# A change to a kernel

A Trainium2 kernel in raw Bass. Each change is traced through the code before it is run; then its result is given, and at the end why.

## The inputs

From the reference program:

~~~python
D_MODEL = 1024
BATCH = 1
SEQ = 1024
DEPTH = 1
MLA_HEADS = 8
MLA_NOPE = 64
MLA_ROPE = 32
MLA_V = 64
MLA_Q_RANK = 256
MLA_KV_RANK = 128
ROPE_THETA = 10000.0
DIFF_HEADS = 4
DIFF_HEAD_DIM = 64
DIFF_V = 2 * DIFF_HEAD_DIM
T5_BUCKETS = 32
T5_MAX_DIST = 128
N_EXPERTS = 32
TOP_K = 4
D_EXPERT = 1024
SWIGLU_LIMIT = 7.0
SWIGLU_ALPHA = 1.702
Q_BLOCK = 128
EXPERT_BLOCK = 128
NORM_EPS = 1e-5
NEG_INF = -1e30
OFF_KV = MLA_Q_RANK
OFF_DQ = OFF_KV + MLA_KV_RANK + MLA_ROPE
OFF_DK = OFF_DQ + DIFF_HEADS * 2 * DIFF_HEAD_DIM
OFF_DV = OFF_DK + DIFF_HEADS * 2 * DIFF_HEAD_DIM
OFF_GATE = OFF_DV + DIFF_HEADS * DIFF_V
IN_TOTAL = OFF_GATE + 2 * D_MODEL
IN_SPLITS = (OFF_KV, OFF_DQ, OFF_DK, OFF_DV, OFF_GATE)
kernel_name = "hybrid_mla_diffattn_t5_moe"
_drawn_inputs = setup_inputs
def setup_inputs(seed: int = 0) -> dict:
    key = jax.random.key(seed)
    ks = jax.random.split(key, 24)
    f32 = jnp.float32
    def nrm(k, shape, scale):
        return jax.random.normal(k, shape, f32) * scale
    mla_q_out = MLA_HEADS * (MLA_NOPE + MLA_ROPE)
    mla_kv_out = MLA_HEADS * (MLA_NOPE + MLA_V)
    x = jax.random.normal(ks[0], (BATCH, SEQ, D_MODEL), f32)
    offset = jax.random.randint(ks[1], (BATCH, 1), 0, 4096, dtype=jnp.int32)
    positions = (offset + jnp.arange(SEQ, dtype=jnp.int32)[None, :]).astype(jnp.int32)
    return {
        "x": x,
        "positions": positions,
        "norm_mix": 1.0 + nrm(ks[2], (DEPTH, D_MODEL), 0.02),
        "w_in": nrm(ks[3], (DEPTH, D_MODEL, IN_TOTAL), D_MODEL ** -0.5),
        "mla_q_norm": 1.0 + nrm(ks[4], (DEPTH, MLA_Q_RANK), 0.02),
        "w_q_b": nrm(ks[5], (DEPTH, MLA_Q_RANK, mla_q_out), MLA_Q_RANK ** -0.5),
        "mla_kv_norm": 1.0 + nrm(ks[6], (DEPTH, MLA_KV_RANK), 0.02),
        "w_kv_b": nrm(ks[7], (DEPTH, MLA_KV_RANK, mla_kv_out), MLA_KV_RANK ** -0.5),
        "diff_lambda": nrm(ks[8], (DEPTH, 4, DIFF_HEAD_DIM), 0.1),
        "diff_subln": 1.0 + nrm(ks[9], (DEPTH, DIFF_V), 0.02),
        "rel_bias": nrm(ks[10], (T5_BUCKETS, DIFF_HEADS), 0.5),
        "w_up_mla": nrm(ks[11], (DEPTH, MLA_HEADS * MLA_V, D_MODEL), (MLA_HEADS * MLA_V) ** -0.5),
        "w_up_diff": nrm(ks[12], (DEPTH, DIFF_HEADS * DIFF_V, D_MODEL), (DIFF_HEADS * DIFF_V) ** -0.5),
        "w_out": nrm(ks[13], (DEPTH, D_MODEL, D_MODEL), D_MODEL ** -0.5),
        "norm_ffn": 1.0 + nrm(ks[14], (DEPTH, D_MODEL), 0.02),
        "w_router": nrm(ks[15], (DEPTH, D_MODEL, N_EXPERTS), D_MODEL ** -0.5),
        "b_router": nrm(ks[16], (DEPTH, N_EXPERTS), 0.01),
        "w1": nrm(ks[17], (DEPTH, N_EXPERTS, D_MODEL, 2 * D_EXPERT), D_MODEL ** -0.5),
        "b1": nrm(ks[18], (DEPTH, N_EXPERTS, 2 * D_EXPERT), 0.02),
        "w2": nrm(ks[19], (DEPTH, N_EXPERTS, D_EXPERT, D_MODEL), D_EXPERT ** -0.5),
        "b2": nrm(ks[20], (DEPTH, N_EXPERTS, D_MODEL), 0.02),
        "norm_final": 1.0 + nrm(ks[21], (D_MODEL,), 0.02),
    }
def setup_inputs(seed=0):
    import zlib
    import numpy as np
    out = dict(_drawn_inputs(seed))
    spreads = {}
    factors = {'mla_q_norm': 4.626,
     'mla_kv_norm': 4.683,
     'b1': 16.43,
     'b2': 18.856,
     'norm_final': 20.755,
     'diff_subln': 16.491,
     'b_router': 3.928,
     'norm_ffn': 4.101}
    for name, (base, spread) in spreads.items():
        noise = np.random.default_rng([zlib.crc32(name.encode()), seed]).standard_normal(out[name].shape)
        drawn = base * np.exp(spread * noise) if base else spread * noise
        out[name] = __import__('jax').numpy.asarray(drawn.astype(out[name].dtype))
    for name, factor in factors.items():
        out[name] = (out[name] * factor).astype(out[name].dtype)
    return out
~~~

## The kernel

This version passes the check below. Parts that the changes do not touch are left out, as marked.

~~~python
from contextlib import ExitStack
import numpy as np
import concourse.bass as bass
from concourse import mybir
F32 = mybir.dt.float32
I32 = mybir.dt.int32
U32 = mybir.dt.uint32
ALU = mybir.AluOpType
ACT = mybir.ActivationFunctionType
AX = mybir.AxisListType.X
P = 128
SEQ = 1024
D = 1024
KT = D // P
TT = SEQ // P
HALF = 512
EPS = 1e-5
NEG = -1e30
MLA_HEADS, NOPE, ROPE, MLA_V = 8, 64, 32, 64
Q_RANK, KV_RANK = 256, 128
HEAD_QK = NOPE + ROPE
DIFF_HEADS, DIFF_DIM, DIFF_V = 4, 64, 128
# ... lines 23 to 30 left out
OFF_DV = OFF_DK + DIFF_HEADS * 2 * DIFF_DIM
OFF_GATE = OFF_DV + DIFF_HEADS * DIFF_V
EXPERTS, TOP_K, D_EXP = 32, 4, 1024
FT = D_EXP // P
LIMIT, ALPHA = 7.0, 1.702
JOB = 256
JH = JOB // P
MID = 192
LIST = SEQ
EXTRA_JOBS = SEQ * TOP_K // JOB
JOBS = EXPERTS + EXTRA_JOBS
TK = TT * TOP_K
# ... lines 43 to 45 left out
HT = 0
Y_MLA = 8192
Y_DIFF = 12288
R = 16384
# ... lines 50 to 61 left out
Y_T, MERGED, W_MERGE, GATE_T = R, 0, R + 8192, R + 14336
W_OUT, X_RES, H2, H2_T, X2 = R + 8192, 8192, 12288, 14336, R + 16384
W_ROUTER, B_ROUTER, LOGITS = 40960, 41216, 41248
CHOSEN, GATES, WEIGHTED = 41504, 42528, 42784
PICKED, MEMBER, EARLIER, PLACE, EXPERT_ROW, ENTRY, FILL, TRI, B_IN, ZERO = (
    43008, 44032, 44288, 44576, 44832, 45280, 45344, 45856, 46880, 49952)
ORDER = 10240
# ... lines 69 to 86 left out
        self.x, self.positions, self.norm_mix, self.w_in = a["x"], a["positions"], a["norm_mix"], a["w_in"]
        self.mla_q_norm, self.w_q_b, self.mla_kv_norm, self.w_kv_b = a["mla_q_norm"], a["w_q_b"], a["mla_kv_norm"], a["w_kv_b"]
        self.diff_lambda, self.diff_subln, self.rel_bias = a["diff_lambda"], a["diff_subln"], a["rel_bias"]
        self.w_up_mla, self.w_up_diff, self.w_out = a["w_up_mla"], a["w_up_diff"], a["w_out"]
# ... lines 91 to 95 left out
class Since:
    def __init__(self, sem, count):
        self.sem, self.count = sem, count
class Chain:
    def __init__(self, eng, sem, base=0):
        self.eng, self.sem, self.n = eng, sem, base
# ... lines 102 to 105 left out
def segments(g, scope, which):
    sizes = [b - a for a, b in zip(SEGMENTS, SEGMENTS[1:] + (ARENA,))]
    for n in which:
        g.arena[n] = scope.enter_context(g.nc.sbuf_tensor(f"arena{n}_{g.generation}", [P, sizes[n]], F32))
    g.generation += 1
def parts(g, scope, n, rows=8):
    g.parts = [scope.enter_context(g.nc.sbuf_tensor(f"parts{s}_{g.generation}", [P, rows * SEQ], mybir.dt.float32r)) for s in range(n)]
    g.generation += 1
def setup(nc, ctx):
    g = Core(nc)
    g.generation = 0
    g.sb = lambda name, shape, dt=F32: ctx.enter_context(nc.sbuf_tensor(name, shape, dt))
    g.sem = lambda name: ctx.enter_context(nc.semaphore(name))
    g.banks = ctx.enter_context(nc.psum_tensor("banks", [P, 8 * HALF], F32))
    g.ident = g.sb("ident", [P, P])
    g.ones = g.sb("ones", [P, P])
    g.flip = g.sb("flip", [P, P])
    g.before = g.sb("before", [P, P])
# ... lines 124 to 127 left out
    g.gain_sub = g.sb("gain_sub", [P, 2])
# ... lines 129 to 134 left out
    g.best, g.best_at = g.sb("best", [P, 8 * TT]), g.sb("best_at", [P, 8 * TT], U32)
    g.total = g.sb("total", [P, 1], I32)
    g.job_expert, g.job_place, g.job_count = (g.sb(n, [P, JOBS + 2], I32) for n in ("job_expert", "job_place", "job_count"))
    g.entries, g.rows = g.sb("entries", [P, (JOBS + 2) * 2 * JH]), g.sb("rows", [P, 2 * JH], I32)
    g.w_in = [g.sem(f"w_in{s}") for s in range(RING_SLOTS)]
# ... lines 140 to 146 stand in the diff
    g.w_pair, g.w_out_in = g.sem("w_pair"), [g.sem(f"w_out_in{c}") for c in range(2)]
    g.ent_in, g.gathered, g.rows_known = g.sem("entries_in"), g.sem("gathered"), g.sem("rows_known")
    g.carried = g.sem("carried")
    g.row_ids = g.sb("row_ids", [P, TT], I32)
    g.listed, g.zeros, g.acc_out = g.sem("listed"), g.sem("zeros"), g.sem("acc_out")
    return g
def at(g, off, n):
    for tensor, start in zip(g.arena, SEGMENTS):
        if start <= off and off + n <= start + tensor.shape[1]:
            return tensor[:, off - start:off - start + n]
    raise ValueError("a region lies across segments of the arena")
def tiled(g, off, a, n):
    return at(g, off, a * n).rearrange("p (a n) -> p a n", a=a)
def bank(g, b, n=1):
    return g.banks[:, b * HALF:(b + n) * HALF]
DV_EARLY = 3
def stage_front(g, io):
    nc = g.nc
    x_in = g.x_in = [g.sem(f"x_in{s}") for s in range(TT // 2)]
    gains_in, turned, ht_ready = (g.sem(n) for n in ("gains_in", "turned", "ht_ready"))
# ... lines 167 to 169 left out
    ht = tiled(g, HT, KT, SEQ)
    xs, hs, junk = tiled(g, X_IN, TT, D), tiled(g, H_N, 2, D), tiled(g, V_MLA, 2, D)
# ... lines 172 to 175 left out
        g.sem(n) for n in ("projected", "lat_out", "lat_sq", "lat_sum", "lat_root", "lat_done"))
    row_made, row_out, row_moved, row_flipped, bias_made, bias_masked = (
        g.sem(n) for n in ("row_made", "row_out", "row_moved", "row_flipped", "bias_made", "bias_masked"))
# ... lines 179 to 181 left out
        g.sem(n) for n in ("value_made", "value_out", "angles", "trig", "latent_steps"))
# ... lines 183 to 199 left out
    toeplitz = nc.dram_tensor("bias_by_distance", (DIFF_HEADS, 384), F32).ap()
    with nc.Block() as block:
        @block.sync
        def _(sp):
            for t in range(TT):
                sp.dma_start(xs[:, t, :], io.x[0, t * P:(t + 1) * P, :]).then_inc(x_in[t // 2], 16)
            for m, col in enumerate((0, P, OFF_KV)):
                sp.dma_start(wst[:, m], w_v[:, :, col:col + P]).then_inc(w_ready[m], 16)
            half = ROPE // 2
            for to, col, n in ((0, OFF_KR, ROPE), (ROPE, OFF_KR + half, half), (ROPE + half, OFF_KR, half)):
                sp.dma_start(wst[:, 3, :, to:to + n], w_v[:, :, col:col + n]).then_inc(w_ready[3], 16)
# ... lines 211 to 217 left out
            for h in range(DIFF_HEADS):
                src = bass.AP(tensor=toeplitz.tensor, offset=h * 384, ap=[[1, P], [1, 256]])
                sp.dma_start(shifted[:, h, :], src).then_inc(row_moved, 16)
            sp.wait_ge(row_moved, 16 + 16 * DIFF_HEADS)
        @block.gpsimd
        def _(pool):
# ... lines 224 to 233 left out
            for out, src in ((pos_i, io.positions.partition_broadcast(P)), (rows[:, :], io.rope_rows),
# ... lines 235 to 237 left out
                pool.dma_start(out, src).then_inc(rows_in, 16)
            for gain, src in ((g.gain_q, io.mla_q_norm), (g.gain_kv, io.mla_kv_norm), (g.gain_sub, io.diff_subln), (g.gain_ffn, io.norm_ffn)):
                pool.dma_start(gain[:, 0:src.shape[1] // P], src.rearrange("a (k p) -> (a p) k", p=P)).then_inc(rows_in, 16)
# ... lines 241 to 247 left out
        def _(act):
            act.dma_start(g.gain_mix[:, :], io.norm_mix.rearrange("a (k p) -> (a p) k", p=P)).then_inc(gains_in, 16)
            act.wait_ge(filled, 6)
            for t in range(TT):
# ... lines 252 to 254 left out
                nc.scalar.activation(root8[:, t:t + 1], total[:, t:t + 1], ACT.Sqrt,
                                     scale=1.0 / D, bias=g.eps[:, 0:1]).then_inc(norm_known, 1)
# ... lines 257 to 332 left out
        def _(dve):
# ... lines 334 to 352 left out
            part1 = 6.28125
            part2 = round((turn - part1) * 2 ** 21) / 2 ** 21
# ... lines 355 to 364 left out
            def argument(quarter, out):
                chain.step(nc.vector.tensor_scalar(turns_i, angle, 1.0 / turn, quarter, ALU.mult, ALU.add))
                chain.step(nc.vector.tensor_copy(turns, turns_i))
                src = angle
                for part in (part1, part2, part3):
                    chain.step(nc.vector.scalar_tensor_tensor(out=out, in0=turns, scalar=-float(part), in1=src, op0=ALU.mult, op1=ALU.add))
                    src = out
# ... lines 372 to 448 left out
def make_pair_biases(g, dve):
    nc, v = g.nc, general_views(g)
    dve.wait_ge(g.general_dma, GENERAL_IN)
    first = Chain(dve, g.general_steps)
# ... lines 453 to 475 left out
        for to, step, col, n in ((0, NOPE, 0, NOPE), (2 * NOPE, ROPE, NOPE, ROPE),
                                 (2 * NOPE + 2 * ROPE, ROPE, NOPE + half, half),
                                 (2 * NOPE + 2 * ROPE + half, ROPE, NOPE, half)):
# ... lines 479 to 491 left out
        for first in (0, 3) if p == MLA_HEADS // 2 - 1 else (0,):
# ... lines 493 to 510 left out
        g.sem(n) for n in ("side_made", "side_taken", "q_rotated", "rot_steps"))
# ... lines 512 to 514 left out
    g.w_head = [g.sem(f"diff_w_head{n}") for n in range(3)]
    UNITS = 2 * TT
    mask = tiled(g, MASK_TILE, 2, SEQ)
    ht = tiled(g, HT, KT, SEQ)
# ... lines 519 to 776 left out
def stage_diff(g, io):
# ... lines 778 to 785 left out
    ht = tiled(g, HT, KT, SEQ)
    part = [g.parts[0][:, n * SEQ:(n + 1) * SEQ] for n in range(10)]
    q_c, k_c, k_low = part[0:2], [part[2:4], part[4:6]], [part[6:8], part[8:10]]
    first, second = slice(0, DIFF_DIM), slice(DIFF_DIM, P)
# ... lines 790 to 794 left out
    with nc.Block() as block:
# ... lines 796 to 816 left out
        def _(pe):
            def attend(general):
# ... lines 819 to 830 left out
                def score(u, c):
# ... lines 832 to 836 left out
                    cols = slice(i * P, (i + 1) * P)
# ... lines 838 to 887 left out
        def _(dve):
# ... lines 889 to 898 left out
            def attend(general):
                end, late_before = key_range(general)
                ahead, fill, done = unit_plan(general)
                def low(n):
                    h, kind, c = unit_of(n, general)
                    cols, src = slice(c * HALF, (c + 1) * HALF), unit_bank(n, general)
                    dve.wait_ge(hi_made, n + 1)
                    if kind == KEY:
                        k0, k1 = k_c[h % 2]
                        nc.vector.tensor_tensor(k_low[h % 2][0][first, cols], src[first], k0[first, cols], ALU.subtract)
                        nc.vector.tensor_tensor(k_low[h % 2][1][second, cols], src[second], k1[second, cols], ALU.subtract).then_inc(lo_made, 1)
                    else:
                        nc.vector.scalar_tensor_tensor(out=q_c[0][second, cols], in0=src[first], scalar=DIFF_SCALE, in1=q_c[0][first, cols],
                                                       op0=ALU.mult, op1=ALU.subtract)
                        nc.vector.scalar_tensor_tensor(out=q_c[1][first, cols], in0=src[second], scalar=DIFF_SCALE, in1=q_c[1][second, cols],
                                                       op0=ALU.mult, op1=ALU.subtract).then_inc(lo_made, 1)
                def row_max(u):
                    h, i = divmod(u, TT)
                    keys, near = (end(i) + 1) * P, 0 if general else max(0, i - 1) * P
                    for c in range(2):
# ... lines 919 to 921 left out
                        if general:
                            dve.wait_ge(g.general_dma, DIFF_BIASES_IN + 16 * (u + 1))
                            nc.vector.tensor_tensor(sc, sc, pair_bias[:, i % 2, :], ALU.add).then_inc(biased, 1)
                        else:
                            nc.vector.tensor_tensor(sc[:, near:keys], sc[:, near:keys],
                                                    bias_t[:, h, 2 * P - (keys - near):2 * P], ALU.add).then_inc(biased, 1)
                        dve.wait_ge(biased, s + 1)
                        nc.vector.reduce_max(neg_max[:, s % HALVES:s % HALVES + 1], sc[:, 0:keys], AX, negate=True).then_inc(max_known, 1)
                def combine(u):
# ... lines 931 to 938 left out
                    nc.vector.scalar_tensor_tensor(out=prob[:, s, 0:keys], in0=prob[:, s + 1, 0:keys], scalar=share[:, i:i + 1],
                                                   in1=prob[:, s, 0:keys], op0=ALU.mult, op1=ALU.add).then_inc(combined, 1)
# ... lines 941 to 971 left out
        def _(act):
            nc.scalar.activation(g.lam[:, 2:4], g.lam[:, 0:2], ACT.Exp).then_inc(lam_steps, 1)
            def attend(general):
                end, late_before = key_range(general)
                ahead, fill, done = unit_plan(general)
                def high(n):
                    h, kind, c = unit_of(n, general)
                    cols, src = slice(c * HALF, (c + 1) * HALF), unit_bank(n, general)
                    act.wait_ge(projected, n + 1)
                    if kind == KEY:
                        k0, k1 = k_c[h % 2]
                        for out, rows in ((k0[first, cols], first), (k0[second, cols], first), (k1[second, cols], second), (k1[first, cols], second)):
                            last = nc.scalar.activation(out, src[rows], ACT.Copy)
                    else:
                        for c0, rows in ((0, first), (1, second)):
                            last = nc.scalar.activation(q_c[c0][rows, cols], src[rows], ACT.Copy, scale=DIFF_SCALE)
                    last.then_inc(hi_made, 1)
# ... lines 989 to 996 left out
                def square(u):
                    h, i = divmod(u, TT)
# ... lines 999 to 1002 left out
                def copy_early(u):
                    keys = min(HALF, (end(u % TT) + 1) * P)
                    act.wait_ge(turned0, u + 1)
                    nc.scalar.activation(prob_t[:, u % 2, 0:keys], bank(g, 4)[:, 0:keys], ACT.Copy).then_inc(pt_act, 1)
                for n in range(ahead):
                    high(n)
                exp(0)
                for u in range(DIFF_STEPS):
                    if u + 1 < DIFF_STEPS:
                        exp(u + 1, (0,))
                    for n in done[u][0]:
                        high(n)
# ... lines 1015 to 1017 left out
                    for n in done[u][1]:
                        high(n)
                    if u >= 2:
                        square(u - 2)
                square(DIFF_STEPS - 2)
# ... lines 1023 to 1129 stand in the diff
            yv = at(g, Y_DIFF, TT * HALF).rearrange("p (a n) -> p a n", n=DIFF_V)
# ... lines 1131 to 1168 stand in the diff
    v.earlier = tiled(g, EARLIER, TT + 1, EXPERTS)
    v.gates = tiled(g, GATES, TT, EXPERTS)
    v.expert_row = at(g, EXPERT_ROW, EXPERTS)
    v.tri = tiled(g, TRI, EXPERTS, EXPERTS)
    v.job_no = at(g, EXPERT_ROW + 352, EXTRA_JOBS).bitcast(I32)
    v.x2 = tiled(g, X2, TT, D)
    return v
def to_lists(g, io, pool, t):
    dest_i, entry = at(g, EXPERT_ROW + 192, TK).bitcast(I32), at(g, ENTRY, 2 * TK)
    for n in range(t * TOP_K, (t + 1) * TOP_K):
        pool.indirect_dma_start(out=io.lists, out_offset=bass.IndirectOffsetOnAxis(ap=dest_i[:, n:n + 1], axis=0),
                                in_=entry[:, 2 * n:2 * n + 2], in_offset=None,
                                bounds_check=EXPERTS * LIST - 1, oob_is_err=True).then_inc(g.listed, 16)
def stage_out(g, io):
    nc = g.nc
    w_out_in, x_in = g.w_out_in, [g.sem(f"x_res{s}") for s in range(2)]
    router_in = g.sem("router_in")
    h2_out = [g.sem(f"h2_out{s}") for s in range(2)]
    ids, fill_out, shifted, exps, ranked, placed, data_ready, chain_s = (
        g.sem("route_" + n) for n in ("ids", "fill_out", "shifted", "exps", "ranked", "placed", "data_ready", "chain"))
    made, added, squared, rooted, normed, turned, h2t_ready, scored, biased, chosen = (
        g.sem("out_" + n) for n in ("made", "added", "squared", "rooted", "normed", "turned", "h2t_ready", "scored", "biased", "chosen"))
    counted, gates_turned, gates_out, bias_made, based = (
# ... lines 1192 to 1197 stand in the diff
    b_r = at(g, B_ROUTER, EXPERTS)
    logits = tiled(g, LOGITS, TT, EXPERTS)
    v = routing_views(g)
    x2, chosen_by, earlier = v.x2, v.chosen, v.earlier
# ... lines 1202 to 1205 left out
    dest_i, sums = at(g, EXPERT_ROW + 192, TK).bitcast(I32), at(g, EXPERT_ROW + 224, TT)
    entry, fill, zero = at(g, ENTRY, 2 * TK), at(g, FILL, 512), at(g, ZERO, D)
# ... lines 1208 to 1212 left out
    used = at(g, ORDER + 416, EXTRA_JOBS)
# ... lines 1214 to 1216 left out
    gates_all, b2_all = at(g, ZERO, SEQ), at(g, B_IN + 2 * D_EXP, D)
    keyed = Since(g.row_made, 1)
    job_id, key, code, place_f = (at(g, ORDER + 64 * n, JOBS) for n in range(4))
    before, perm = at(g, ORDER + 256, JOBS)[0:JOBS], at(g, ORDER + 320, JOBS)[0:JOBS]
    rank_of, key_of = at(g, ORDER + 384, 1)[0:JOBS], at(g, ORDER + 400, 1)[0:JOBS]
    code_of = at(g, ORDER + 448, P)[0:JOBS]
    with nc.Block() as block:
        @block.sync
        def _(sp):
# ... lines 1226 to 1229 left out
            sp.dma_start(w_out[:, OUT_FIRST:, :], out_weights(io)[:, OUT_FIRST:, :]).then_inc(w_out_in[1], 16)
# ... lines 1231 to 1239 left out
            for dst, src in ((at(g, B_IN + 2 * D_EXP, D)[0:EXPERTS], io.b2), (at(g, B_IN, 2 * D_EXP)[0:EXPERTS], io.b1)):
                sp.dma_start(dst, src).then_inc(g.bias_in, 16)
# ... lines 1242 to 1245 left out
        def _(pool):
# ... lines 1247 to 1278 left out
            first = g.entries[:, 0:2 * JH].rearrange("p (h c) -> p h c", c=2)
            pool.dma_start(first, io.lists[0:JOB, :].rearrange("(h p) c -> p h c", p=P)).then_inc(g.ent_in, 16)
            pool.wait_ge(g.ent_in, 16)
            nc.gpsimd.tensor_copy(g.rows[:, 0:JH], first.bitcast(I32)[:, :, 0]).then_inc(g.rows_known, 1)
# ... lines 1283 to 1285 left out
        def _(pe):
            def project(t):
                if t >= 2:
                    pe.wait_ge(added, t - 1)
                for c, ks, h in ((0, range(OUT_FIRST), 0), (0, range(OUT_FIRST), 1), (1, range(OUT_FIRST, KT), 0), (1, range(OUT_FIRST, KT), 1)):
# ... lines 1291 to 1297 stand in the diff
                pe.wait_ge(normed, t + 1)
                if t >= 1:
                    pe.wait_ge(h2t_ready, t)
                for k in range(KT):
                    last = nc.tensor.transpose(bank(g, 4, 2)[:, k * P:(k + 1) * P], h2[:, t % 2, k * P:(k + 1) * P], g.ident[:, :])
                last.then_inc(turned, 1)
# ... lines 1304 to 1312 left out
            def rank(t):
# ... lines 1314 to 1316 left out
                cols = bank(g, 7)[:, t * EXPERTS:(t + 1) * EXPERTS]
                nc.tensor.matmul(cols, g.before[:, :], member[:, t, :], start=True, stop=False)
                nc.tensor.matmul(cols, g.ones[:, :], earlier[:, t, :], start=False, stop=True).then_inc(placed, 1)
# ... lines 1320 to 1344 left out
            for t in range(TT):
# ... lines 1346 to 1352 left out
                if t == 6:
                    pe.wait_ge(keyed.sem, keyed.count + 1)
                    nc.tensor.transpose(bank(g, 3)[0:JOBS, 0:P], key, g.ident[:, :])
                    nc.tensor.transpose(bank(g, 3)[0:JOBS, P:2 * P], code, g.ident[:, :]).then_inc(counted, 1)
            pe.wait_ge(keyed.sem, keyed.count + 2)
            nc.tensor.matmul(bank(g, 0)[:, 0:JOBS], code_of, perm, start=True, stop=True).then_inc(counted, 1)
        @block.scalar
        def _(act):
# ... lines 1361 to 1364 left out
            for t in range(TT):
# ... lines 1366 to 1368 left out
                nc.scalar.activation(root[:, t:t + 1], total[:, t:t + 1], ACT.Sqrt, scale=1.0 / D, bias=g.eps[:, 0:1]).then_inc(rooted, 1)
# ... lines 1370 to 1376 left out
            nc.scalar.activation(gates_t, bank(g, 2, 2)[0:EXPERTS], ACT.Copy).then_inc(gates_out, 1)
            for t in range(TT):
                act.wait_ge(bias_made, t + 1)
                nc.scalar.activation(x2[:, t, :], bank(g, 4 + 2 * (t % 2), 2), ACT.Copy).then_inc(based, 1)
        @block.vector
        def _(dve):
            chain = g.chain = Chain(dve, chain_s)
            def add(t):
                s = t % 2
                if t >= 2:
                    dve.wait_ge(h2_out[s], 16 * (t // 2))
                    dve.wait_ge(turned, t - 1)
                dve.wait_ge(made, t + 1)
                dve.wait_ge(x_in[s], 16 * (t // 2) + 16)
                nc.vector.tensor_tensor(x2[:, t, :], bank(g, 2 * s, 2), x[:, s, :], ALU.add).then_inc(added, 1)
# ... lines 1392 to 1395 left out
            def copy(t):
                dve.wait_ge(turned, t + 1)
# ... lines 1398 to 1500 left out
            src = bank(g, 2)[:, :].rearrange("p (f e) -> p e f", e=EXPERTS)
# ... lines 1502 to 1519 left out
def load_weights(g, io, eng, expert, slot):
    w1, w2 = weight_slots(g)
    if slot < 4:
        src = io.w1.rearrange("e (k p) n -> p e k n", p=P)
        for s in range(2):
            col = s * D_EXP + slot * 2 * P
            eng.dma_start(w1[slot][:, s].unsqueeze(1), src[:, bass.ds(expert, 1), :, col:col + 2 * P]).then_inc(g.w_in[slot], 16)
    else:
        src = io.w2.rearrange("e (k p) n -> p e k n", p=P)
        col = (slot - 4) * HALF
# ... lines 1530 to 1547 left out
def stage_experts(g, io):
# ... lines 1549 to 1552 left out
    made, g_ready, l_ready, s_ready, gs_ready, act_ready = (
        g.sem("moe_" + n) for n in ("made", "g_ready", "l_ready", "s_ready", "gs_ready", "act_ready"))
    y_made, yg_dve, yg_act = (g.sem("moe_" + n) for n in ("y_made", "yg_dve", "yg_act"))
    act_hi_ready, act_lo_ready, w_hi_ready, w_lo_ready, piece_used = (
# ... lines 1557 to 1581 left out
    with nc.Block() as block:
# ... lines 1583 to 1660 left out
        def _(pe):
# ... lines 1662 to 1747 left out
            with nc.Fori(0, JOBS, engines=[mybir.EngineType.PE], hint_back_edge=True) as n:
                with pe.If(total > n):
                    count = pe.value_load(g.job_count[0:1, bass.ds(n, 1)], min_val=0, max_val=SEQ)
# ... lines 1751 to 1768 left out
        def _(act):
            def take_x(n, wide):
                if wide:
                    for k in range(KT):
                        if k % 2 == 0:
                            act.wait_ge(x_turned, 4 * n + (k // 2 + 1))
                        last = nc.scalar.activation(x_hi[:, k, :], bank(g, 4 + k // 2)[:, (k % 2) * JOB:(k % 2 + 1) * JOB], ACT.Copy,
                                                    scale=g.gain_ffn[:, k:k + 1])
# ... lines 1777 to 1779 left out
                for k in range(KT // 2, KT):
                    if k % 2 == 0:
                        act.wait_ge(x_turned, 4 * n + k // 2 + 1)
                    nc.scalar.activation(xt[:, k, 0:P], bank(g, 4 + k // 2)[:, (k % 2) * JOB:(k % 2) * JOB + P], ACT.Copy,
                                         scale=g.gain_ffn[:, k:k + 1]).then_inc(xt_act, 1)
            def high(n, q, wide):
                if q % 4 == 0:
                    act.wait_ge(g.w_in[4 + q // 4], 16 * n + 16)
                if wide and q < 4:
                    first_free(act, n, W1_PIECES + q - 4)
                if wide and q >= 4:
                    second_free(act, n, q - 4)
                if not wide and q >= 6:
                    act.wait_ge(piece_used, 2 * n + (q - 5))
                nc.scalar.activation(second_part(q, wide)[:, 0], piece_of(q), ACT.Copy).then_inc(w_hi_ready, 1)
# ... lines 1795 to 1873 left out
            with act.Fori(0, JOBS) as n:
                with act.If(total > n):
                    count = act.value_load(g.job_count[0:1, bass.ds(n, 1)], min_val=0, max_val=SEQ)
# ... lines 1877 to 1890 left out
        def _(dve):
# ... lines 1892 to 1905 left out
            def low(n, q, wide):
                dve.wait_ge(w_hi_ready, 8 * n + (q + 1))
                part = second_part(q, wide)
                nc.vector.tensor_tensor(part[:, 1], piece_of(q), part[:, 0], ALU.subtract).then_inc(w_lo_ready, 1)
# ... lines 1910 to 1912 left out
            def job(n, wide, count, next_count, expert):
# ... lines 1914 to 1923 left out
                def join(c, s):
                    dst, ready, limit = ((glu, g_ready, LIMIT), (lin, l_ready, LIMIT + 1.0))[s]
# ... lines 1926 to 1932 left out
                def plain(c, s):
                    dst, ready, limit = ((glu, g_ready, LIMIT), (lin, l_ready, LIMIT + 1.0))[s]
# ... lines 1935 to 1938 left out
                for c in range(4):
# ... lines 1940 to 1962 left out
                    if wide:
                        with dve.If(count > MID):
                            low_act(act_lo[:, fs, 0:JOB], slice(0, JOB)).then_inc(act_lo_ready, 1)
                        with dve.Else():
                            low_act(act_lo[:, fs, 0:P], slice(0, P))
                            low_act(act_hi[:, fs, MID:JOB], slice(P, MID)).then_inc(act_lo_ready, 1)
                    else:
                        low_act(act_lo[:, fs, 0:P], slice(0, P)).then_inc(act_lo_ready, 1)
# ... lines 1971 to 1995 left out
                if wide:
                    with dve.If(count > MID):
                        whole(2)
                        dve.sem_inc(low_added.sem, 2)
                        next_low()
                    with dve.Else():
# ... lines 2002 to 2009 left out
                        dve.wait_ge(low_added.sem, 2 * n + (low_added.count + 1))
                        nc.vector.tensor_scalar(yg[upper, 1, :], low_sums, weight(n, 1)[upper], None, ALU.mult).then_inc(yg_dve, 1)
                        dve.wait_ge(yg_dve, 2 * n + 4)
                        dve.sem_inc(low_added.sem, 1)
                else:
                    whole(1)
                    dve.sem_inc(low_added.sem, 2)
            dve.sem_inc(yg_dve, 2)
# ... lines 2018 to 2022 left out
            with dve.Fori(0, JOBS) as n:
                with dve.If(total > n):
                    expert = dve.value_load(g.job_expert[0:1, bass.ds(n, 1)], min_val=0, max_val=EXPERTS - 1)
                    count = dve.value_load(g.job_count[0:1, bass.ds(n, 1)], min_val=0, max_val=SEQ)
                    next_count = dve.value_load(g.job_count[0:1, bass.ds(n + 1, 1)], min_val=0, max_val=SEQ)
                    with dve.If(count > P):
                        job(n, True, count, next_count, expert)
                    with dve.Else():
                        job(n, False, count, next_count, expert)
# ... lines 2032 to 2038 left out
                nc.vector.scalar_tensor_tensor(out=end.y[:, t, :], in0=end.x[:, t, :], scalar=end.inv[:, t:t + 1], in1=end.gain,
                                               op0=ALU.mult, op1=ALU.mult).then_inc(end.normed, 1)
def program(nc, io):
    ctx = ExitStack()
# ... lines 2043 to 2049 stand in the diff
                    stage(g, io)
            with ExitStack() as late:
# ... lines 2052 to 2060 stand in the diff
        with ExitStack() as scope:
            parts(g, scope, 2)
            stage_experts(g, io)
_INS = ['x', 'positions', 'norm_mix', 'w_in', 'mla_q_norm', 'w_q_b', 'mla_kv_norm', 'w_kv_b', 'diff_lambda', 'diff_subln',
        'rel_bias', 'w_up_mla', 'w_up_diff', 'w_out', 'norm_ffn', 'w_router', 'b_router', 'w1', 'b1', 'w2', 'b2', 'norm_final']
def kernel(**inputs):
# ... lines 2067 to 2081 left out
    dram['out'] = nc.dram_tensor("out_0", (1, SEQ, D), _mybir.dt.float32, kind="ExternalOutput").ap()
    dram['acc'] = nc.dram_tensor("acc_rows", (ROWS, D), F32).ap()
    dram['h2'] = nc.dram_tensor("h2_rows", (ROWS, D), F32).ap()
# ... lines 2085 to 2089 left out
~~~

## The check

Each version is built for the chip and then run in the instruction-level simulator with its race detector on. The run must end, and the outputs must be finite and agree with the reference within bounds. A version can fail by a data race, a semaphore race, a deadlock, NaN or inf, wrong values, a read of memory that it has not written, or a refusal by the build. The simulator fills memory that was never written with NaN and refuses most reads of bytes that still belong to an earlier tile. The race detector takes semaphore waits and drains, with what follows from them, as order. Queue order serves between TensorE's matmuls and transposes, except in the row-tile case below; on another engine it does not order a compute instruction's write after an earlier compute instruction's read, whatever the distance. It also counts as data races, when nothing orders them, two engines on one PSUM bank and 32-partition quadrant, reads included; two matmuls from different row tiles of one tiling mode into one bank and quadrant; and two Pool instructions in which different Q7 cores both read or both write the same 16 partitions, the cores being counted from each operand's start partition. A wait on an engine's compute instruction covers its earlier compute instructions. Most reads of SBUF or PSUM bytes last written under another tensor's name are refused, padding included.

## Change 1, to the kernel above

~~~diff
--- before.py
+++ after.py
@@ -140,7 +140,7 @@
     g.scattered_positions = g.sb("scattered_positions", [P, 1], I32)
     g.rope, g.bias_far = g.sb("rope", [P, 2]), g.sb("bias_far", [P, DIFF_HEADS])
     g.arena = [None] * len(SEGMENTS)
-    segments(g, ctx, (0, 2))
+    segments(g, ctx, (0,))
     g.squared, g.rooted, g.inverted, g.normed = (g.sem(n) for n in ("squared", "rooted", "inverted", "normed"))
     g.general_dma, g.general_steps = g.sem("general_dma"), g.sem("general_steps")
     g.bias_in = g.sem("route_bias_in")
@@ -1023,107 +1023,167 @@
                 square(DIFF_STEPS - 1)
             either(g, act, attend)
 OUT_FIRST = 3
+RAW_SLOTS, F_PIECES = 4, 6
 def out_weights(io):
     return io.w_out.rearrange("(k p) n -> p k n", p=P)
-def stage_merge(g, io):
+def stage_merge(g, io, scope):
     nc = g.nc
     sub_steps = g.sem("sub_steps")
     GAIN, ROOTED, INVERTED, NORMED, ALL_NORMED = 1, 2, 3, 4, 5
     turned, copied_a, copied_d = g.sem("y_turned"), g.sem("y_copied_act"), g.sem("y_copied_dve")
-    w_tile = [g.sem(f"w_merge{s}") for s in range(2)]
+    w_raw_in = [Since(g.w_head[0], 64), Since(g.w_head[1], 32), Since(g.w_head[2], 32), Since(g.sem("w_merge"), 0)]
     h_hi_ready, h_lo_ready, w_hi_ready, w_lo_ready = (g.sem("merge_" + n) for n in ("h_hi", "h_lo", "w_hi", "w_lo"))
-    made, gated, scaled, merged = (g.sem("merge_" + n) for n in ("made", "gated", "scaled", "merged"))
-    ht, yt = tiled(g, HT, KT, SEQ), tiled(g, Y_T, KT, SEQ)
+    used, made, gated, scaled, merged = (g.sem("merge_" + n) for n in ("used", "made", "gated", "scaled", "merged"))
+    F32R = mybir.dt.float32r
+    tensor = lambda name, n, dt: scope.enter_context(nc.sbuf_tensor("merge_" + name, [P, n], dt))
+    by_tile = lambda a: a[:, :].rearrange("p (k t) -> p k t", k=KT)
+    y_hi = by_tile(tensor("y_high", KT * SEQ, F32R))
+    g.out_first = tensor("out_first", OUT_FIRST * D, F32)
+    raw = tensor("raw", RAW_SLOTS * HALF, F32)[:, :].rearrange("p (s k n) -> p s k n", s=RAW_SLOTS, k=4)
+    gate = tensor("gate", 4 * HALF, F32)[:, :].rearrange("p (a n) -> p a n", a=4)
+    part = [tensor("part0", 2 * HALF, F32R)]
+    y_lo = by_tile(tensor("y_low", KT * SEQ, F32R))
+    h_lo = by_tile(tensor("h_low", KT * SEQ, F32R))
+    h_hi = by_tile(tensor("h_high", KT * SEQ, F32R))
+    part += [tensor("part1", 2 * HALF, F32R), tensor("part2", 2 * HALF, F32R)]
+    part = [a[:, :].rearrange("p (y k n) -> p y k n", y=2, k=4) for a in part]
+    ht = tiled(g, HT, KT, SEQ)
     y_m, y_d = tiled(g, Y_MLA, TT, HALF), tiled(g, Y_DIFF, TT, HALF)
-    h_hi, h_lo = (part[:, :].rearrange("p (k t) -> p k t", k=KT) for part in g.parts[0:2])
-    w_parts = g.parts[2][:, :].rearrange("p (s c b k n) -> p s c b k n", s=2, c=2, b=2, k=KT)
     out = tiled(g, MERGED, KT, SEQ)
-    gate = tiled(g, GATE_T, 4, HALF)
-    w = [[tiled(g, W_MERGE + 3072 * s + o, n, P) for o, n in ((0, KT), (1024, KT), (2048, 4), (2560, 4))] for s in range(2)]
     w_in = io.w_in.rearrange("(k p) n -> p k n", p=P)
     w_um, w_ud = (a.rearrange("(k p) n -> p k n", p=P) for a in (io.w_up_mla, io.w_up_diff))
+    PIECES = KT * F_PIECES
+    half_of = lambda h: slice(h * HALF, (h + 1) * HALF)
+    turn_bank = lambda r: bank(g, (0, 1, 4, 5)[r % 4])
+    def source(p):
+        f, j = divmod(p, F_PIECES)
+        if j < 2:
+            return (w_um, w_ud)[j][:, 0:4, f * P:(f + 1) * P]
+        col = OFF_GATE + (j // 2 - 1) * D + f * P
+        return w_in[:, 4 * (j % 2):4 * (j % 2) + 4, col:col + P]
     with nc.Block() as block:
         @block.sync
         def _(sp):
-            def load(f, s):
-                for dst, src, col in zip(w[s], (w_in, w_in, w_um, w_ud), (OFF_GATE, OFF_GATE + D, 0, 0)):
-                    sp.dma_start(dst, src[:, :, bass.ds(f * P + col, P)]).then_inc(w_tile[s], 16)
-            load(0, 0)
-            load(1, 1)
-            with sp.Fori(1, KT // 2) as i:
-                for s in range(2):
-                    sp.wait_ge(made, 4 * i + 2 * s)
-                    load(2 * i + s, s)
-            sp.wait_ge(made, 2 * KT)
-            sp.dma_start(at(g, W_OUT, OUT_FIRST * D).rearrange("p (k n) -> p k n", n=D), out_weights(io)[:, 0:OUT_FIRST, :]).then_inc(g.w_out_in[0], 16)
+            for p in range(PIECES):
+                if p >= RAW_SLOTS:
+                    sp.wait_ge(w_lo_ready, p - RAW_SLOTS + 1)
+                sp.dma_start(raw[:, p % RAW_SLOTS], source(p)).then_inc(w_raw_in[p % RAW_SLOTS].sem, 16)
+                if p == F_PIECES:
+                    sp.dma_start(g.out_first[:, :].rearrange("p (k n) -> p k n", n=D), out_weights(io)[:, 0:OUT_FIRST, :]).then_inc(g.w_out_in[0], 16)
         @block.tensor
         def _(pe):
-            for n in range(16):
-                a, h = divmod(n, 2)
-                src = y_m if a < 4 else y_d
-                if n in (8, 9):
+            def turn_y(r):
+                b, h, a = r // 8, r // 4 % 2, r % 4
+                if r in (8, 12):
                     pe.wait_ge(sub_steps, (NORMED, ALL_NORMED)[h])
-                if n >= 8:
-                    pe.wait_ge(copied_a if n % 2 == 0 else copied_d, (n - 8) // 2 + 1)
+                if r >= 4:
+                    pe.wait_ge(copied_d, r - 3)
                 for t in range(4):
-                    last = nc.tensor.transpose(bank(g, n % 8)[:, t * P:(t + 1) * P], src[:, 4 * h + t, (a % 4) * P:(a % 4 + 1) * P], g.ident[:, :])
+                    last = nc.tensor.transpose(turn_bank(r)[:, t * P:(t + 1) * P], (y_m, y_d)[b][:, 4 * h + t, a * P:(a + 1) * P], g.ident[:, :])
                 last.then_inc(turned, 1)
-            pe.wait_ge(copied_a, 8)
-            pe.wait_ge(copied_d, 8)
-            pe.sem_inc(made, 2)
-            with pe.Fori(0, KT // 2) as i:
-                for s in range(2):
-                    pe.wait_ge(w_tile[s], 64 * i + 64)
-                    halves = [slice(h * HALF, (h + 1) * HALF) for h in range(2)]
-                    for h, cols in enumerate(halves):
-                        pe.wait_ge(merged, 4 * i + 2 * s + h + 1)
-                        for b, k0 in ((2, 0), (3, 4)):
-                            for k in range(4):
-                                nc.tensor.matmul(bank(g, 4 * h + b), w[s][b][:, k, :], yt[:, k0 + k, cols], start=(k == 0), stop=(k == 3))
-                    pe.wait_ge(h_lo_ready, KT)
-                    pe.wait_ge(w_hi_ready, 2 * i + s + 1)
-                    pe.wait_ge(w_lo_ready, 2 * i + s + 1)
-                    for h, cols in enumerate(halves):
-                        for b in range(2):
-                            for k in range(KT):
-                                for c, part in ((0, h_hi), (0, h_lo), (1, h_hi)):
-                                    last = nc.tensor.matmul(bank(g, 4 * h + b), w_parts[:, s, c, b, k, :], part[:, k, cols],
-                                                            start=(k == 0 and c == 0 and part is h_hi), stop=(k == KT - 1 and c == 1))
+            def piece(p):
+                f, j = divmod(p, F_PIECES)
+                pe.wait_ge(w_lo_ready, p + 1)
+                for h in range(2):
+                    if j < 2:
+                        sums, hi, lo, k0 = bank(g, 4 * h + 2 + j), y_hi, y_lo, 4 * j
+                        if f == 0:
+                            pe.wait_ge(copied_d, 8 * j + 4 * h + 4)
+                        else:
+                            pe.wait_ge(scaled, 4 * (f - 1) + 2 * j + h + 1)
+                        first, final = True, True
+                    else:
+                        sums, hi, lo, k0 = bank(g, 4 * h + j // 2 - 1), h_hi, h_lo, 4 * (j % 2)
+                        first, final = j % 2 == 0, j % 2 == 1
+                    for k in range(4):
+                        if j >= 2 and f == 0 and h == 0:
+                            pe.wait_ge(h_lo_ready, k0 + k + 1)
+                        x_high, x_low = hi[:, k0 + k, half_of(h)], lo[:, k0 + k, half_of(h)]
+                        nc.tensor.matmul(sums, part[p % 3][:, 0, k, :], x_high, start=first and k == 0, stop=False)
+                        nc.tensor.matmul(sums, part[p % 3][:, 0, k, :], x_low, start=False, stop=False)
+                        last = nc.tensor.matmul(sums, part[p % 3][:, 1, k, :], x_high, start=False, stop=final and k == 3)
+                    if h == 0 and j in (3, 5):
                         last.then_inc(made, 1)
+                last.then_inc(used, 1)
+            for r in range(8):
+                turn_y(r)
+            piece(0)
+            for r in range(8, 16):
+                turn_y(r)
+            for p in range(1, PIECES):
+                piece(p)
         @block.scalar
         def _(act):
+            def high(p):
+                w = w_raw_in[p % RAW_SLOTS]
+                act.wait_ge(w.sem, w.count + 16 * (p // RAW_SLOTS + 1))
+                if p >= 3:
+                    act.wait_ge(used, p - 2)
+                nc.scalar.activation(part[p % 3][:, 0], raw[:, p % RAW_SLOTS], ACT.Copy).then_inc(w_hi_ready, 1)
+            def copy_y(r):
+                b, h, a = r // 8, r // 4 % 2, r % 4
+                act.wait_ge(turned, r + 1)
+                dst = y_hi[:, 4 * b + a, half_of(h)]
+                if b == 0:
+                    nc.scalar.activation(dst, turn_bank(r), ACT.Copy).then_inc(copied_a, 1)
+                else:
+                    nc.scalar.activation(dst, turn_bank(r), ACT.Copy, scale=g.gain_sub[:, 1:2]).then_inc(copied_a, 1)
+            def gate_of(f, b, h):
+                p = F_PIECES * f + 3 + 2 * b
+                if h == 0:
+                    act.wait_ge(made, 2 * f + b + 1)
+                else:
+                    act.wait_ge(used, p + 1)
+                if f >= 1:
+                    act.wait_ge(merged, 2 * (f - 1) + h + 1)
+                nc.scalar.activation(gate[:, 2 * h + b, :], bank(g, 4 * h + b), ACT.Sigmoid).then_inc(gated, 1)
             act.wait_ge(sub_steps, GAIN)
             nc.scalar.activation(g.ssq[:, :], g.ssq[:, :], ACT.Sqrt, scale=1.0 / DIFF_V, bias=g.eps[:, 0:1]).then_inc(sub_steps, 1)
-            for n in range(0, 16, 2):
-                act.wait_ge(turned, n + 1)
-                if n < 8:
-                    last = nc.scalar.activation(yt[:, n // 2, 0:HALF], bank(g, n % 8), ACT.Copy)
-                else:
-                    last = nc.scalar.activation(yt[:, n // 2, 0:HALF], bank(g, n % 8), ACT.Copy, scale=g.gain_sub[:, 1:2])
-                last.then_inc(copied_a, 1)
+            for r in range(4):
+                copy_y(r)
+            high(0)
+            for r in range(4, 8):
+                copy_y(r)
+            high(1)
+            for r in range(8, 16):
+                copy_y(r)
             for k in range(KT):
                 nc.scalar.activation(h_hi[:, k, :], ht[:, k, :], ACT.Copy).then_inc(h_hi_ready, 1)
-            def high(s, rounds):
-                act.wait_ge(w_tile[s], 64 * rounds + 64)
-                nc.scalar.activation(w_parts[:, s, 0], at(g, W_MERGE + 3072 * s, 2 * SEQ).rearrange("p (b k n) -> p b k n", b=2, k=KT),
-                                     ACT.Copy).then_inc(w_hi_ready, 1)
-            def gates(i, last):
-                for s in range(2):
-                    if not (last and s == 1):
-                        act.wait_ge(made, 4 * i + 2 * s + 2)
-                        high(1 - s, i + s)
-                    for u in (2 * s, 2 * s + 1):
-                        act.wait_ge(made, 4 * i + u + 3)
-                        for b in range(2):
-                            nc.scalar.activation(gate[:, 2 * (u % 2) + b, :], bank(g, 4 * (u % 2) + b), ACT.Sigmoid).then_inc(gated, 1)
-            high(0, 0)
-            with act.Fori(0, KT // 2 - 1) as i:
-                gates(i, False)
-            gates(KT // 2 - 1, True)
+                if k == 3:
+                    high(2)
+            for p in range(PIECES):
+                f, j = divmod(p, F_PIECES)
+                if j in (3, 5):
+                    gate_of(f, j // 2 - 1, 0)
+                    gate_of(f, j // 2 - 1, 1)
+                if p + 3 < PIECES:
+                    high(p + 3)
         @block.vector
         def _(dve):
-            dve.sem_inc(merged, 2)
+            def low(p):
+                dve.wait_ge(w_hi_ready, p + 1)
+                nc.vector.tensor_tensor(part[p % 3][:, 1], raw[:, p % RAW_SLOTS], part[p % 3][:, 0], ALU.subtract).then_inc(w_lo_ready, 1)
+            def copy_y(r):
+                b, h, a = r // 8, r // 4 % 2, r % 4
+                dve.wait_ge(copied_a, r + 1)
+                hi, lo = y_hi[:, 4 * b + a, half_of(h)], y_lo[:, 4 * b + a, half_of(h)]
+                if b == 0:
+                    nc.vector.tensor_tensor(lo, turn_bank(r), hi, ALU.subtract).then_inc(copied_d, 1)
+                else:
+                    nc.vector.scalar_tensor_tensor(out=lo, in0=turn_bank(r), scalar=g.gain_sub[:, 1:2], in1=hi, op0=ALU.mult, op1=ALU.subtract).then_inc(copied_d, 1)
+            def scale(f, b, h):
+                tile = gate[:, 2 * h + b, :]
+                dve.wait_ge(gated, 4 * f + 2 * b + h + 1)
+                nc.vector.tensor_tensor(tile, bank(g, 4 * h + 2 + b), tile, ALU.mult).then_inc(scaled, 1)
+                if b == 1:
+                    dve.wait_ge(scaled, 4 * f + 2 + h + 1)
+                    nc.vector.tensor_tensor(out[:, f, half_of(h)], gate[:, 2 * h, :], gate[:, 2 * h + 1, :], ALU.add).then_inc(merged, 1)
             nc.vector.tensor_scalar(g.gain_sub[:, 1:2], g.gain_sub[:, 0:1], 1.0 - LAMBDA_INIT, None, ALU.mult).then_inc(sub_steps, 1)
+            for r in range(4):
+                copy_y(r)
+            low(0)
+            for r in range(4, 8):
+                copy_y(r)
             dve.wait_ge(sub_steps, ROOTED)
             nc.vector.reciprocal(g.ssq[:, :], g.ssq[:, :]).then_inc(sub_steps, 1)
             dve.wait_ge(sub_steps, INVERTED)
@@ -1131,38 +1191,22 @@
             for rows in (slice(0, 16), slice(16, 32)):
                 nc.vector.tensor_tensor(yv[:, rows], yv[:, rows], g.ssq[:, rows].unsqueeze(2).broadcast_to([P, 16, DIFF_V]),
                                         ALU.mult).then_inc(sub_steps, 1)
-            for n in range(1, 16, 2):
-                dve.wait_ge(turned, n + 1)
-                if n < 8:
-                    last = nc.vector.tensor_copy(yt[:, n // 2, HALF:], bank(g, n % 8))
-                else:
-                    last = nc.vector.tensor_scalar(yt[:, n // 2, HALF:], bank(g, n % 8), g.gain_sub[:, 1:2], None, ALU.mult)
-                last.then_inc(copied_d, 1)
-            dve.wait_ge(turned, 16)
+            low(1)
+            for r in range(8, 16):
+                copy_y(r)
             for k in range(KT):
                 dve.wait_ge(h_hi_ready, k + 1)
                 nc.vector.tensor_tensor(h_lo[:, k, :], ht[:, k, :], h_hi[:, k, :], ALU.subtract).then_inc(h_lo_ready, 1)
-            def low(f, s):
-                dve.wait_ge(w_hi_ready, f + 1)
-                nc.vector.tensor_tensor(w_parts[:, s, 1], at(g, W_MERGE + 3072 * s, 2 * SEQ).rearrange("p (b k n) -> p b k n", b=2, k=KT),
-                                        w_parts[:, s, 0], ALU.subtract).then_inc(w_lo_ready, 1)
-            def merge(i, last):
-                for s in range(2):
-                    if not (last and s == 1):
-                        low(2 * i + s + 1, 1 - s)
-                    for h in range(2):
-                        n = 4 * i + 2 * s + h
-                        for b in range(2):
-                            dve.wait_ge(gated, 2 * n + b + 1)
-                            nc.vector.tensor_tensor(gate[:, 2 * h + b, :], bank(g, 4 * h + 2 + b), gate[:, 2 * h + b, :], ALU.mult).then_inc(scaled, 1)
-                        dve.wait_ge(scaled, 2 * n + 2)
-                        nc.vector.tensor_tensor(out[:, bass.ds(2 * i + s, 1), h * HALF:(h + 1) * HALF], gate[:, 2 * h, :],
-                                                gate[:, 2 * h + 1, :], ALU.add).then_inc(merged, 1)
-            low(0, 0)
-            with dve.Fori(0, KT // 2 - 1) as i:
-                merge(i, False)
-            merge(KT // 2 - 1, True)
-            dve.wait_ge(merged, 2 * KT + 2)
+                if k == 3:
+                    low(2)
+            for p in range(PIECES):
+                f, j = divmod(p, F_PIECES)
+                if j in (3, 5):
+                    scale(f, j // 2 - 1, 0)
+                    scale(f, j // 2 - 1, 1)
+                if p + 3 < PIECES:
+                    low(p + 3)
+            dve.wait_ge(merged, 2 * KT)
 def routing_views(g):
     v = Core(g.nc)
     v.chosen = tiled(g, CHOSEN, TK, EXPERTS)
@@ -1192,6 +1236,7 @@
         g.sem("table_" + n) for n in ("counted", "gates_turned", "gates_out", "bias_made", "based"))
     bias_in, bias_turned = g.bias_in, g.sem("table_bias_turned")
     w_out, merged = tiled(g, W_OUT, KT, D), tiled(g, MERGED, KT, SEQ)
+    w_of = [g.out_first[:, k * D:(k + 1) * D] for k in range(OUT_FIRST)] + [w_out[:, k, :] for k in range(OUT_FIRST, KT)]
     x, h2 = tiled(g, X_RES, 2, D), tiled(g, H2, 2, D)
     h2t = at(g, H2_T, 2 * D).rearrange("p (s k t) -> p s k t", s=2, k=KT)
     w_r = tiled(g, W_ROUTER, KT, EXPERTS)
@@ -1291,7 +1336,7 @@
                     if t == 0 and h == 0:
                         pe.wait_ge(w_out_in[c], 16)
                     for k in ks:
-                        last = nc.tensor.matmul(bank(g, 2 * (t % 2) + h), merged[:, k, t * P:(t + 1) * P], w_out[:, k, h * HALF:(h + 1) * HALF],
+                        last = nc.tensor.matmul(bank(g, 2 * (t % 2) + h), merged[:, k, t * P:(t + 1) * P], w_of[k][:, h * HALF:(h + 1) * HALF],
                                                 start=(k == 0), stop=(k == KT - 1))
                 last.then_inc(made, 1)
             def turn(t):
@@ -2043,7 +2088,7 @@
     with ctx, nc.allow_non_contiguous_dma(reason="columns of gains and biases: a few KiB"):
         g = setup(nc, ctx)
         with ExitStack() as scope:
-            segments(g, scope, (3, 1))
+            segments(g, scope, (2, 3, 1))
             with ExitStack() as early:
                 segments(g, early, (4, 5))
                 for stage in (stage_front, stage_mla):
@@ -2052,9 +2097,8 @@
                 parts(g, late, 1, 10)
                 stage_diff(g, io)
         with ExitStack() as scope:
-            parts(g, scope, 3)
-            stage_merge(g, io)
-        segments(g, ctx, (3, 4))
+            stage_merge(g, io, scope)
+        segments(g, ctx, (2, 3, 4))
         with ExitStack() as scope:
             segments(g, scope, (1, 5))
             stage_out(g, io)
~~~

### Trace

1. The hunks.
- `setup`: segment 2 leaves the kernel-long `ctx`.
- `stage_merge` head: new tensors `y_high`, `out_first`, `raw` (4 slots), `gate`, `part0..2`, `y_low`, `h_low`, `h_high`; `w_raw_in` reuses `g.w_head[0..2]` with bases 64, 32, 32; new semaphore `used`.
- SP: 48 piece loads, and the `out_first` load.
- PE: `turn_y` into banks 0, 1, 4, 5; `piece(p)` into banks 2, 3, 6, 7 (j<2) and 0, 1, 4, 5 (j>=2).
- ACT: `high`, `copy_y`, `gate_of`. DVE: `low`, `copy_y`, `scale`.
- `stage_out`: `w_of` reads `g.out_first` for k<3.
- `program`: segment 2 allocated in the first scope, freed, then allocated again after the merge.

2. Space in the merge scope, fp32 elements per partition: 8192 + 3072 + 2048 + 2048 + 1024 + 3×8192 + 2×1024 = 43008, or 168 KiB. Before: three `parts` of 8192 (24576) plus segment 2. `SEGMENTS` is left out. The merge reads HT, Y_MLA and Y_DIFF up to 16384, and the old stage used `W_MERGE` at R+8192 and `GATE_T` up to R+16384, so segment 0 is about 16384 and segment 2 lies above R. 16384 + 43008 = 59392 elements = 232 KiB, above 224 KiB active.

3. Is step 2 sound? Only segment 0 is live in the merge, and `at(g, Y_DIFF, TT*HALF)` covers 12288 to 16384. Segment numbering may not match that guess: `at` looks up any `g.arena` tensor, freed or not. If segment 0 is 0 to 8192 and segment 1 is 8192 to 16384 (X_RES 8192 to H2_T end 16384, allocated afresh with `(1, 5)` for `stage_out`), then the passing merge reads Y_MLA and Y_DIFF through the freed `arena1` handle. That fits: `MERGED` at 0 with 8192 elements survives in segment 0, and `Y_T` at R of 8192 starts a further segment. Step 2 is corrected: segment 0 is 8192, the total is 51200 elements = 200 KiB plus the small constants, against about 208 KiB usable. The exact total cannot be formed, as lines 124 to 127 and 129 to 134 are left out.

4. The freed `arena1` under the new tensors. First scope, order (2, 3, 1): `arena1` sits at offset S2+S3 above segment 0. In the passing merge, W_MERGE and GATE_T (R+8192 to R+16384) and Y_T (R to R+8192) were all used with segments 0 and 2 live; W_OUT is R+8192 with 8192 elements in one segment, loaded early in the merge and read in `stage_out`, so segment 2 covers it. Whether segment 2 is R to R+16384 is left out; with that size the new prefix `y_high`+`out_first`+`raw`+`gate`+`part0` = 8192+3072+2048+2048+1024 = 16384 fills it exactly. `y_low` (8192) then lies on segment 3 (X2, 8192), and `h_low` on `arena1`, as the old `parts` order (parts0 on 3, h_lo = parts1 on 1, guarded by `dve.wait_ge(turned, 16)`) confirms.

5. That removed wait: is `h_low` written over y_m/y_d before PE finishes the transposes? DVE `copy_y(15)` waits `copied_a >= 16`; ACT `copy_y(15)` waited `turned >= 16`. The `h_lo` writes come later on DVE, so all 16 rounds of transposes precede them. DVE's own reads of `yv` were ordered through `pe.wait_ge(sub_steps, ALL_NORMED)` at r=12. The chain stands in for the lost line.

6. `out_first` in `stage_out`: it is read under its own name after its scope closes. It lies at segment-2 offset 8192 to 11264, that is R+8192 = W_OUT rows k=0..2. The new `arena2` covers it, but `stage_out` loads only `w_out[:, OUT_FIRST:, :]`, from offset 11264. The bytes were last written as `merge_out_first`, so the name matches. Whether `stage_out` writes R to R+8192 does not touch it. `w_out_in[0]` reaches 16 from the one DMA at p=6.

7. `w_raw_in` bases: the counts left on `g.w_head` come from lines left out. Slot 0: p=0 waits 64+16=80, p=44 waits 64+192. Slot reuse: SP at p=4 waits `w_lo_ready >= 1`; `low(0)` followed `high(0)`, so both readers of the slot are done, and one DMA per semaphore is in flight.

8. `turn_y` banks: r=4 reuses bank 0 after `copied_d >= 1`, which follows `copied_a >= 1`. ACT reads the bank, then DVE after `copied_a`; no two engines overlap. r=15 waits `copied_d >= 12`, bank 5 last used at r=11. `gain_sub[:, 1:2]` on ACT is behind `sub_steps >= GAIN`; on DVE behind its wait for ROOTED.

9. `sub_steps` order: DVE gain (1), ACT Sqrt (2), reciprocal (3), two multiplies (4, 5); each increment waits on the one before, except 5, which follows 4 on one engine.

10. Progress at the start. `piece(0)` needs `w_lo_ready >= 1` and `copied_d` 4, 8: both come from DVE before the norm. `piece(1)` needs `low(1)` and `copied_d` 12, 16. `piece(2)` writes banks 0 and 4 after `copied_d >= 16` was waited in `piece(1)`. `low(2)` comes at k=3; `piece(3)` needs `h_lo_ready` 5..8, then `high(3)` waits `used >= 1`. No cycle at the start.

11. Steady state. ACT at loop p issues `high(p+3)` waiting `used >= p+1`. At p=3: `gate_of(0,0,0)` waits `made >= 1`, given inside `piece(3)`; h=1 waits `used >= 4`; then `high(6)`. DVE at p=3: `scale` waits `gated` 1, 2, then `low(6)`. `piece(6)` (f=1, j=0) waits `scaled` 1, 2 for banks 2, 6; `piece(7)` waits 3, 4 for banks 3, 7. Counts agree; `merged` ends at 16 = `2*KT`.

12. Gate banks have no explicit wait on `gated`. Is bank 0 rewritten in `piece(8)` while the sigmoid reads it? `piece(6)` waited `scaled >= 2`, which follows `gated >= 2`. Banks 1, 5 in `piece(10)`: `piece(7)` waited `scaled >= 4`. Covered transitively. Does DVE read bank 2 after its matmuls? `gated` follows `made`, a later PE matmul, and matmuls complete in program order per the Trainium skill, "PSUM — Partial Sum Buffer".

13. `part[p%3][:, 1]` rewrite by `low(p)`: waits `w_hi_ready >= p+1`, and `high(p)` waited `used >= p-2`. `gate` rewrite: `merged >= 2(f-1)+h+1` covers the add reading both tiles.

14. `out[:, f]` overwrites `ht[:, f]` (MERGED = HT = 0). The first write, at p=5, follows `gated`, hence `piece(3)`, which waited `h_lo_ready >= 8`; that covers DVE's and ACT's reads of all `ht`.

15. Accumulation: one group per bank, `start` at k=0 of j=0,1,2,4; j=3,5 continue with k0=4 and `w_in[:, 4:8]`. Gate b=0 multiplies bank 4h+2 (MLA), b=1 bank 4h+3. The `made` matmul at h=0 carries one increment, `used` sits on the h=1 matmul. Each DVE instruction takes at most one PSUM input; both matmul operands are float32r.

16. Weighing: no race, cycle or wrong index follows from the printed lines. The riskiest accesses are the `h_lo` write over `arena1`, closed by `dve.wait_ge(copied_a, r + 1)` at r=15, and the `out_first` read, whose placement matches W_OUT if segment 2 is 16384. The `w_head` bases and the tight space total rest on lines left out. The forecast is a pass.

Verdict before the run: it passes the check (chance of passing: 66 in 100).

### Result

The version passed the check. It also gave the right result on a Trainium2 chip.

## Why change 1 passed

A near version read memory that it had not written, or went out of bounds:

~~~text
RuntimeError: Attempt to read data for sbuf tensor arena2_4 (id: 50) accessed memory that's potentially conflicting with
  - merge_out_first (line 1038, 
~~~

From that version to this one:

~~~diff
--- before.py
+++ after.py
@@ -1039,5 +1039,5 @@
     by_tile = lambda a: a[:, :].rearrange("p (k t) -> p k t", k=KT)
     y_hi = by_tile(tensor("y_high", KT * SEQ, F32R))
-    out_first = tensor("out_first", OUT_FIRST * D, F32)
+    g.out_first = tensor("out_first", OUT_FIRST * D, F32)
     raw = tensor("raw", RAW_SLOTS * HALF, F32)[:, :].rearrange("p (s k n) -> p s k n", s=RAW_SLOTS, k=4)
     gate = tensor("gate", 4 * HALF, F32)[:, :].rearrange("p (a n) -> p a n", a=4)
@@ -1070,5 +1070,5 @@
                 sp.dma_start(raw[:, p % RAW_SLOTS], source(p)).then_inc(w_raw_in[p % RAW_SLOTS].sem, 16)
                 if p == F_PIECES:
-                    sp.dma_start(out_first[:, :].rearrange("p (k n) -> p k n", n=D), out_weights(io)[:, 0:OUT_FIRST, :]).then_inc(g.w_out_in[0], 16)
+                    sp.dma_start(g.out_first[:, :].rearrange("p (k n) -> p k n", n=D), out_weights(io)[:, 0:OUT_FIRST, :]).then_inc(g.w_out_in[0], 16)
         @block.tensor
         def _(pe):
@@ -1237,4 +1237,5 @@
     bias_in, bias_turned = g.bias_in, g.sem("table_bias_turned")
     w_out, merged = tiled(g, W_OUT, KT, D), tiled(g, MERGED, KT, SEQ)
+    w_of = [g.out_first[:, k * D:(k + 1) * D] for k in range(OUT_FIRST)] + [w_out[:, k, :] for k in range(OUT_FIRST, KT)]
     x, h2 = tiled(g, X_RES, 2, D), tiled(g, H2, 2, D)
     h2t = at(g, H2_T, 2 * D).rearrange("p (s k t) -> p s k t", s=2, k=KT)
@@ -1336,5 +1337,5 @@
                         pe.wait_ge(w_out_in[c], 16)
                     for k in ks:
-                        last = nc.tensor.matmul(bank(g, 2 * (t % 2) + h), merged[:, k, t * P:(t + 1) * P], w_out[:, k, h * HALF:(h + 1) * HALF],
+                        last = nc.tensor.matmul(bank(g, 2 * (t % 2) + h), merged[:, k, t * P:(t + 1) * P], w_of[k][:, h * HALF:(h + 1) * HALF],
                                                 start=(k == 0), stop=(k == KT - 1))
                 last.then_inc(made, 1)
~~~

The weak place is the early load of the first `OUT_FIRST` blocks (128 rows each) of `w_out`. In the passing kernel the merge wrote them through `at(g, W_OUT, OUT_FIRST * D)` into segment 2, which lived in `ctx` for the whole kernel, so writer and reader used one tensor. The change frees segment 2 during the merge and allocates it again with `segments(g, ctx, (2, 3, 4))`, as `arena2_4`. The DMA now writes `merge_out_first`.

The deciding rule is the check's, repeated by the message: most reads of SBUF or PSUM bytes last written under another tensor's name are refused. The near version's `project` read `w_out[:, k, h * HALF:(h + 1) * HALF]` for k = 0 to 2 through `arena2_4`; the message names that tensor against `merge_out_first`, and the operand of these matmuls is the only read that the repair changes. This version keeps the handle as `g.out_first`, and `w_of` reads blocks 0 to 2 through it, behind `pe.wait_ge(w_out_in[c], 16)`. `stage_out` loads only `w_out[:, OUT_FIRST:, :]`, which leaves those 3072 elements alone.

`out_first` follows the 8192 elements of `y_high`, matching W_OUT = R + 8192 if segment 2 starts at R; then both names address the same bytes, and the near version would likely be right on a chip (not run).

The trace in hindsight. The forecast was right. Step 6 decided it: the bytes are written and read as `merge_out_first`. Step 2's "segment 0 is about 16384" was false; step 3 replaced it with 8192, total 51200. Step 4's "loaded early in the merge" is false of the passing merge that it describes: there the load of `W_OUT` follows `sp.wait_ge(made, 2 * KT)`, at the end, and brings only k = 0 to 2; the load became early with the change. Steps 3, 4 and 6 inferred the segment sizes from offsets, `SEGMENTS` being left out; step 7 left the `w_head` bases 64, 32, 32 unchecked. The pass settles that the space suffices, that those bases hold and that the `h_low` write is safe where it lies, though not the segment sizes themselves; the message confirms that `out_first` overlaps `arena2_4`.

To carry over. When a change frees a region and allocates it again between a prefetch in one stage and its use in the next, check that the later read goes through the same tensor name that the prefetch wrote, and that later loads skip those bytes.
